# A change to a kernel

A Trainium2 kernel in raw Bass. Each change is traced through the code before it is run; then its result is given, and at the end why.

## The inputs

From the reference program:

~~~python
D_MODEL = 1024
BATCH = 1
SEQ = 256
DEPTH = 2
DEC_BATCH = 8
DEC_SEQ = 16
PAST_LEN = 512
CHUNK = 64
N_A_LAYERS = DEPTH // 2
N_B_LAYERS = DEPTH - N_A_LAYERS
RWKV_HEAD = 64
RWKV_HEADS = D_MODEL // RWKV_HEAD
DECAY_LORA = 64
AAA_LORA = 64
GATE_LORA = 128
GN_EPS = 64e-5
DIFF_HEADS = 8
DIFF_DH = D_MODEL // (2 * DIFF_HEADS)
ROT_DIM = DIFF_DH // 4
ROPE_THETA = 500000.0
Q_BLOCK = 128
SUBLN_EPS = 1e-5
PEER_HEADS = 8
PEER_KEYS = 128
PEER_EXPERTS = PEER_KEYS * PEER_KEYS
PEER_DKEY = 256
PEER_DHALF = PEER_DKEY // 2
PEER_TOPK = 16
PEER_ROWS = 64
DN_ALPHA = (2.0 * DEPTH) ** 0.25
DN_BETA = (8.0 * DEPTH) ** -0.25
LN_EPS = 1e-5
kernel_name = "yoco_rwkv7_diffattn_peer_stream_step"
F32 = jnp.float32
~~~

The reference program's inputs, by name, type and shape:

~~~text
x_prompt: float32 [1, 256, 1024]
x_sample: float32 [8, 16, 1024]
state_wkv: float32 [1, 8, 16, 64, 64]
state_shift: float32 [1, 8, 1, 1024]
cache_k: float32 [8, 512, 8, 2, 64]
cache_v: float32 [8, 512, 8, 128]
rwkv_mu: float32 [1, 6, 1024]
rwkv_w_rkv: float32 [1, 3, 1024, 1024]
rwkv_w0: float32 [1, 1024]
rwkv_w1: float32 [1, 1024, 64]
rwkv_w2: float32 [1, 64, 1024]
rwkv_a0: float32 [1, 1024]
rwkv_a1: float32 [1, 1024, 64]
rwkv_a2: float32 [1, 64, 1024]
rwkv_g1: float32 [1, 1024, 128]
rwkv_g2: float32 [1, 128, 1024]
rwkv_k_k: float32 [1, 1024]
rwkv_k_a: float32 [1, 1024]
rwkv_r_k: float32 [1, 16, 64]
rwkv_lnx_g: float32 [1, 1024]
rwkv_lnx_b: float32 [1, 1024]
rwkv_w_out: float32 [1, 1024, 1024]
w_kv: float32 [1024, 2048]
diff_w_q: float32 [1, 1024, 1024]
diff_lambda: float32 [1, 4, 64]
diff_subln_g: float32 [1, 128]
diff_w_o: float32 [1, 1024, 1024]
ln_mix_g: float32 [2, 1024]
ln_mix_b: float32 [2, 1024]
ln_ffn_g: float32 [2, 1024]
ln_ffn_b: float32 [2, 1024]
peer_w_query: float32 [2, 1024, 2048]
peer_sub_keys: float32 [2, 2, 128, 128]
peer_u: float32 [2, 16384, 1024]
peer_v: float32 [2, 16384, 1024]
~~~

## The kernel

This version passes the check below. Parts that the changes do not touch are left out, as marked.

~~~python
import math
from contextlib import ExitStack, contextmanager
import numpy as np
import concourse.bass as bass
from concourse import mybir
F32 = mybir.dt.float32
U32 = mybir.dt.uint32
I32 = mybir.dt.int32
ALU = mybir.AluOpType
ACT = mybir.ActivationFunctionType
AX = mybir.AxisListType
P = 128
D = 1024
KD = D // P
# ... lines 15 to 18 left out
TOK = TILES * P
L = 16
NCH = P // L
H, N = 16, 64
# ... lines 23 to 36 left out
    at, where = 0, {}
# ... lines 38 to 75 left out
    def by(self, n=1):
        self.made += n
        return self.sem, n
    def at(self, n):
        return self.sem, self.base + n
# ... lines 81 to 89 left out
    def sig(self, name):
        if name not in self.signals:
            self.signals[name] = Signal(self.ctx, self.nc, name)
        return self.signals[name]
# ... lines 94 to 105 left out
    before = [s.made for s in counted]
# ... lines 107 to 126 left out
class Operands:
    NAMES = ("a", "r", "B", "k", "v", "e_end", "B_end", "K_end")
    def __init__(self, core, ctx, name, parts, side="left"):
        self.core = core
# ... lines 131 to 142 left out
    def at(self, name, cols):
        part, first = divmod(cols.start, HALF)
        return self.tile[:, part, self.NAMES.index(name), first:first + cols.stop - cols.start]
def rwkv_operands(core, io):
# ... lines 147 to 149 left out
    with ExitStack() as ctx:
# ... lines 151 to 158 left out
        xT, dxT = sb("xT", [P, KD, TOK + DEC_BATCH]), sb("dxT", [P, KD, TOK])
        mixed = sb("mixed", [P, 2, KD, TOK])
# ... lines 161 to 163 left out
        hidden = sb("hidden", [P, TOK])
# ... lines 165 to 186 left out
        with nc.Block(no_gpsimd_drain=True) as block:
# ... lines 188 to 242 left out
            def _(pe):
# ... lines 244 to 246 left out
                def lora(m):
# ... lines 248 to 250 left out
                    out = aux[0:n, "wag".index(m) % 2, 0:TOK]
# ... lines 252 to 300 left out
                for i in range(KD):
# ... lines 302 to 305 left out
                    pe.transpose(aux[:, i % 2, TOK:TOK + DEC_BATCH], shift_rows[:, i * P:(i + 1) * P],
# ... lines 307 to 328 left out
            def _(act):
# ... lines 330 to 332 left out
                def inner(m, f):
# ... lines 334 to 337 left out
                    act.activation(hidden[0:n, :], aux[0:n, i % 2, 0:TOK], f).then_inc(*hid_done.by())
# ... lines 339 to 355 left out
                for i in range(KD):
                    act.wait_ge(*xT_psum.at(i + 1))
                    act.copy(xT[:, i, :], aux[:, i % 2, 0:TOK + DEC_BATCH]).then_inc(*xT_done.by())
# ... lines 359 to 396 left out
            def _(dve):
                own = in_order(dve, dve_steps)
                s_cur = xT[:, :, SEQ:TOK].rearrange("p k (b s) -> p k b s", s=DEC_SEQ)
                s_dx = dxT[:, :, SEQ:TOK].rearrange("p k (b s) -> p k b s", s=DEC_SEQ)
                wide = lambda x: x.unsqueeze(2).broadcast_to([P, H, N])
                def mix(m):
# ... lines 403 to 405 left out
                    for i in range(KD):
                        c = PLAN[j][1] * KD + i
                        ins = dve.scalar_tensor_tensor(mixed[:, j % 2, i, :], dxT[:, i, :], mu_cols[:, c:c + 1], xT[:, i, 0:TOK], ALU.mult, ALU.add)
# ... lines 409 to 466 left out
                own(dve.tensor_tensor(s_dx[:, :, :, 0], xT[:, :, TOK:], s_cur[:, :, :, 0], ALU.subtract))
# ... lines 468 to 489 left out
def wkv_chunks(core, ops, w, t):
# ... lines 491 to 495 left out
    with ExitStack() as ctx:
# ... lines 497 to 521 left out
        with nc.Block(no_gpsimd_drain=True) as block:
# ... lines 523 to 527 left out
            def _(pe):
# ... lines 529 to 556 left out
                def squares(g, out, left, right):
                    for h in range(GH):
                        mm = pe.matmul(bank[out][:, h * P:(h + 1) * P], left[:, h], right[:, h])
# ... lines 560 to 612 left out
                for g in range(NG + 1):
                    front, b = g < NG, g - 1
                    back = b >= 0
                    if front:
                        features(g)
                    if back:
# ... lines 619 to 622 left out
                    if back:
# ... lines 624 to 626 left out
                    if back:
# ... lines 628 to 630 left out
                    if back:
# ... lines 632 to 634 left out
                    if back:
# ... lines 636 to 638 left out
                    if back:
# ... lines 640 to 642 left out
                    if back:
# ... lines 644 to 646 left out
                    if back:
                        state_terms(b, 1)
            @block.scalar
            def _(act):
# ... lines 651 to 656 left out
                for g in range(NG + 1):
                    front, b = g < NG, g - 1
                    back = b >= 0
# ... lines 660 to 674 left out
                    if back:
# ... lines 676 to 680 left out
                    if back:
# ... lines 682 to 684 left out
                    if back:
                        terms(b, 1)
            @block.vector
            def _(dve):
# ... lines 689 to 711 left out
                for g in range(NG + 1):
                    front, b = g < NG, g - 1
                    back = b >= 0
                    if back:
# ... lines 716 to 721 left out
                    if back:
# ... lines 723 to 725 left out
                    if back:
# ... lines 727 to 731 left out
                    if back:
# ... lines 733 to 773 left out
def wkv_states(core, io, w, t, beside):
# ... lines 775 to 778 left out
    PAIRS, PH2 = H // 2, H // 4
    half = lambda r: slice(r * N, (r + 1) * N)
    with ExitStack() as ctx:
        Yt = ctx.enter_context(nc.sbuf_tensor(f"Yt_{t}", [P, PAIRS, P], F32))
# ... lines 783 to 787 left out
        before = lambda c, q: start[:, q // PH2, c, q % PH2, :] if sample else G[:, c, q, :]
# ... lines 789 to 963 left out
def layer_norm_roots(core, act, mv, rstd, tiles=range(TILES)):
# ... lines 965 to 967 left out
def project_and_norm(core, io, actT, weight, layer, name, tiles):
    nc = core.nc
    with ExitStack() as ctx:
# ... lines 971 to 980 left out
        with nc.Block(no_gpsimd_drain=True) as block:
            @block.sync
            def _(sp):
                for k in range(KD // 2):
                    sp.dma_start(wt[:, 2 * k:2 * k + 2, :], weight[k]).then_inc(*pn_w[k].by(16))
# ... lines 986 to 1032 left out
                dve.wait_ge(*lam_exp.at(1))
                own(dve.tensor_tensor(neg_lam[:], dot[:, 1:2], dot[:, 0:1], ALU.subtract))
                own(dve.tensor_scalar(neg_lam[:], neg_lam[:], -LAM_INIT, None, ALU.add))
        core.end_stage()
def top16(dve, steps, passed, values, places, source):
    own = in_order(dve, steps)
    dve.sem_inc(*passed.by())
    for v, s in zip(values, source):
        ins = dve.max(v[:, 0:8], s)
    own(ins)
    dve.sem_inc(*passed.by())
    for v, p, s in zip(values, places, source):
        dve.max_index(p[:, 0:8], v[:, 0:8], s)
    for v, s in zip(values, source):
        ins = dve.match_replace(s, v[:, 0:8], s, -3.0e38)
    own(ins)
    dve.sem_inc(*passed.by())
    for v, s in zip(values, source):
        ins = dve.max(v[:, 8:16], s)
    own(ins)
    dve.sem_inc(*passed.by())
    for v, p, s in zip(values, places, source):
        ins = dve.max_index(p[:, 8:16], v[:, 8:16], s)
    own(ins)
class Picks:
    HC = 2 * PH
    GROUP = 4
    def __init__(self, core, ctx, scores, layer):
        def sb(name, shape, dt=F32):
            return ctx.enter_context(core.nc.sbuf_tensor(f"pk_{name}_{layer}", shape, dt))
        HC = self.HC
        self.core, self.scores = core, scores
        self.best, self.best_at = sb("best", [P, TILES, HC, PTOP]), sb("best_at", [P, TILES, HC, PTOP], U32)
        self.best_at_f = sb("best_at_f", [P, HC, PTOP])
        self.top, self.top_at = sb("top", [P, PH, PTOP]), sb("top_at", [P, PH, PTOP], U32)
        self.found, self.gate, self.norm = sb("found", [P, 2, SLOTS]), sb("gate", [P, SLOTS]), sb("norm", [P, PH])
        self.gates = self.gate[:].rearrange("p (h k) -> p h k", k=PTOP)
        self.steps, self.passed = core.sig("choose_steps"), core.sig("passed")
        self.gate_arg, self.gate_exp, self.picked, self.turned = (core.sig(n) for n in ("gate_arg", "gate_exp", "picked", "turned"))
    def best_of(self, dve, t, group):
        heads = range(group * self.GROUP, (group + 1) * self.GROUP)
        top16(dve, self.steps, self.passed, [self.best[:, t, m, :] for m in heads],
              [self.best_at[:, t, m, :] for m in heads], [self.scores[:, t, m, :] for m in heads])
    def choose(self, dve, t):
        core, own = self.core, in_order(dve, self.steps)
        best, best_at, best_at_f, top, top_at, found = self.best[:, t], self.best_at[:, t], self.best_at_f, self.top, self.top_at, self.found
        digit, digit_f = (x.rearrange("p (c m) k -> p c (m k)", c=2) for x in (best_at, best))
        cand = self.scores[:, t].rearrange("p (h c) k -> p h (c k)", c=2)
        heads4 = [P, PH, PTOP, PTOP]
        two = best.rearrange("p (h c) k -> p h c k", c=2)
        dve.tensor_copy(best_at_f[:], best_at)
        own(dve.tensor_tensor(cand.rearrange("p h (i j) -> p h i j", j=PTOP), two[:, :, 0, :].unsqueeze(3).broadcast_to(heads4),
                              two[:, :, 1, :].unsqueeze(2).broadcast_to(heads4), ALU.add))
        top16(dve, self.steps, self.passed, [top[:, h, :] for h in range(PH)], [top_at[:, h, :] for h in range(PH)], [cand[:, h, :] for h in range(PH)])
        flat = top_at[:].rearrange("p h k -> p (h k)")
        dve.tensor_scalar(digit[:, 0, :], flat, 4, None, ALU.logical_shift_right)
        own(dve.tensor_scalar(digit[:, 1, :], flat, 15, None, ALU.bitwise_and))
        if t > 0:
            dve.wait_ge(*self.turned.at(t))
        own(dve.tensor_tensor(self.gates, top[:], top[:, :, 0:1].broadcast_to([P, PH, PTOP]), ALU.subtract))
        dve.sem_inc(*self.gate_arg.by())
        own(dve.tensor_copy(digit_f, digit))
        two_at = best_at_f[:].rearrange("p (h c) k -> p h c k", c=2)
        hot = cand.rearrange("p h (k j) -> p (h k) j", j=PTOP)
        hot4 = hot.rearrange("p (h k) j -> p h k j", k=PTOP)
        for c in range(2):
            own(dve.tensor_tensor(hot, core.const("iota").unsqueeze(1).broadcast_to([P, SLOTS, PTOP]),
                                  digit_f[:, c, :].unsqueeze(2).broadcast_to([P, SLOTS, PTOP]), ALU.is_equal))
            own(dve.tensor_tensor(hot4, hot4, two_at[:, :, c, :].unsqueeze(2).broadcast_to(heads4), ALU.mult))
            own(dve.tensor_reduce(found[:, c, :], hot, AX.X, ALU.add))
        dve.wait_ge(*self.gate_exp.at(t + 1))
        own(dve.tensor_reduce(self.norm[:], self.gates, AX.X, ALU.add))
        own(dve.reciprocal(self.norm[:], self.norm[:]))
        own(dve.tensor_tensor(self.gates, self.gates, self.norm[:].unsqueeze(2).broadcast_to([P, PH, PTOP]), ALU.mult))
        dve.sem_inc(*self.picked.by())
    def exponent(self, act, t):
        act.wait_ge(*self.gate_arg.at(t + 1))
        act.activation(self.gate[:], self.gate[:], ACT.Exp).then_inc(*self.gate_exp.by())
def experts(core, io, layer, xT):
    nc = core.nc
# ... lines 1113 to 1125 stand in the diff
        ring = sb("ring", [P, PLACES, 2 * D])
        area = sb("scores", [P, TILES * HC * PK])
        scores = area[:].rearrange("p (t m k) -> p t m k", t=TILES, m=HC)
        picks_in = area[:].rearrange("p (b q x) -> p b q x", b=2, q=QUARTERS)
        staging = sb("staging", [P, 2 * PK * QUARTER])
        picks_out = staging[:].rearrange("p (b i w) -> p b i w", b=2, i=PK)
        qT = staging[:, 0:8 * TOK].rearrange("p (m t) -> p m t", m=8)
        g, b, res = (staging[:, i * D:(i + 1) * D] for i in range(3))
        weight = sb("weight", [P, W_PLACES, CHUNK, TOK])
        keysT = sb("keysT", [P, 2, P])
        hot_a, hot_b = sb("hot_a", [P, 2, FOUR, P]), sb("hot_b", [P, 2, FOUR, P])
        slots = sb("slots", [P, 2, 3, P])
        stats, mv, rstd = sb("stats", [P, 2, 6]), sb("mv", [P, 2]), sb("rstd", [P, 1])
        acc = ctx.enter_context(nc.psum_tensor(f"ex_acc_{layer}", [P, 2 * TILES, HALF], F32))
        work = ctx.enter_context(nc.psum_tensor(f"ex_work_{layer}", [P, 2, HALF], F32))
        picks = Picks(core, ctx, scores, layer)
        came = [core.sig(f"loaded{i}") for i in range(PLACES)]
        keys_in, vec_in = core.sig("keys_in"), core.sig("vectors_in")
        q_psum, q_done, s_psum, s_done = core.sig("rows_psum"), core.sig("rows_copied"), core.sig("s_psum"), core.sig("ps_done")
        d_psum, d_done, v_psum, weighed = core.sig("dots_psum"), core.sig("dots_done"), core.sig("rows_summed"), core.sig("weighed")
# ... lines 1146 to 1164 stand in the diff
            freed.append(q_psum.at(2 * i + 2))
        U_PIECE, V_PIECE = {}, {}
        def expect_u(pair):
            U_PIECE[pair] = len(pieces)
            pieces.append(io["expert_u"][layer, pair])
            freed.append(d_psum.at(2 * pair + 2))
        def expect_v(at, pair):
            V_PIECE[at] = len(pieces)
            pieces.append(io["expert_v"][layer, pair])
            freed.append(v_psum.at(2 * at + 2))
        PAIRS = CHUNK // 2
        for pair in range(EARLY * PAIRS):
            expect_u(pair)
        for n in range(CHUNKS):
# ... lines 1179 to 1185 stand in the diff
        def sets_ahead(block):
            return [SETS * t + PER_BLOCK * (block - s) + i for t, s in enumerate(START) if s <= block < s + SETS // PER_BLOCK for i in range(PER_BLOCK)]
        with nc.Block(no_gpsimd_drain=True) as block:
            @block.sync
            def _(sp):
                loaded = [0]
                def load(upto):
                    for n in range(loaded[0], upto):
                        if n >= PLACES:
# ... lines 1195 to 1220 stand in the diff
                picks_of(1)
                for n in range(CHUNKS):
# ... lines 1223 to 1230 stand in the diff
                    for t in range(TILES):
                        sp.wait_ge(*normed.at(t + 1))
                        sp.dma_start(row_tile(io["y_prompt"], io["y_sample"], t), core.x_tok[:, t, :]).then_inc(*core.sig("stored").by(16))
                    sp.wait_ge(*core.sig("stored").at(16 * TILES))
            @block.tensor
            def _(pe):
                def key_products(q):
                    pe.wait_ge(*q_done.at(4 * q + 4))
                    if q == 0:
                        pe.wait_ge(*keys_in.at(16))
                    for t in range(TILES):
                        n = TILES * q + t
                        if n >= 6:
                            pe.wait_ge(*s_done.at(n - 5))
                        for m in range(4 * q, 4 * q + 4):
                            mm = pe.matmul(acc[:, n % 6, (m % 4) * P:(m % 4 + 1) * P], qT[:, m % 8, t * P:(t + 1) * P], keysT[:, m % 2, :])
                        mm.then_inc(*s_psum.by())
                def dots(i):
                    if i % 2 == 0:
                        pe.wait_ge(*ready(U_PIECE[i // 2]))
                    if i >= 2:
                        pe.wait_ge(*d_done.at(i - 1))
                    else:
                        pe.wait_ge(*q_done.at(HC))
                    u = tile(U_PIECE[i // 2]).rearrange("p (b k e) -> p b k e", b=2, k=KD)[:, i % 2]
                    for k in range(KD):
                        mm = pe.matmul(work[:, i % 2, 0:TOK], u[:, k, :], xT[:, k, :], start=(k == 0), stop=(k == KD - 1))
                    mm.then_inc(*d_psum.by())
                def turn_slots(t):
                    pe.wait_ge(*picks.picked.at(t + 1))
                    if t > 0:
                        pe.wait_ge(*turn_done.at(t))
                    for i, src in enumerate((picks.found[:, 0, :], picks.found[:, 1, :], picks.gate[:])):
                        mm = pe.transpose(acc[:, 0, i * P:(i + 1) * P], src, ident)
                    mm.then_inc(*picks.turned.by())
                def spread(n):
                    pe.wait_ge(*a_hot.at(n + 1))
                    pe.wait_ge(*b_hot.at(n + 1))
                    if n >= 5:
                        pe.wait_ge(*p_done.at(n - 4))
                    for i in range(FOUR):
                        mm = pe.matmul(acc[:, 1 + n % 5, i * P:(i + 1) * P], hot_a[:, n % 2, i, :], hot_b[:, n % 2, i, :])
                    mm.then_inc(*p_psum.by())
                def rows(n, i):
                    at = n * CHUNK + i
                    if i % 2 == 0:
                        pe.wait_ge(*ready(V_PIECE[at // 2]))
                    pe.wait_ge(*weighed.at(at + 1))
                    v = tile(V_PIECE[at // 2])[:, i % 2 * D:(i % 2 + 1) * D]
                    for t in range(TILES):
                        for h in range(2):
                            mm = pe.matmul(acc[:, 2 * t + h, :], weight[:, place(n), i, t * P:(t + 1) * P], v[:, h * HALF:(h + 1) * HALF],
                                           start=(at == 0), stop=(at == CHUNK * CHUNKS - 1))
                    mm.then_inc(*v_psum.by())
                for m in range(HC):
                    if m % 2 == 0:
                        pe.wait_ge(*ready(m // 2))
                    if m >= 2:
                        pe.wait_ge(*q_done.at(m - 1))
                    w = tile(m // 2).rearrange("p (k n) -> p k n", k=KD)
                    for k in range(KD):
                        mm = pe.matmul(work[:, m % 2, 0:TOK], w[:, k, (m % 2) * P:(m % 2 + 1) * P], xT[:, k, :], start=(k == 0), stop=(k == KD - 1))
                    mm.then_inc(*q_psum.by())
                    if m % 4 == 0 and m > 0:
                        key_products(m // 4 - 1)
                key_products(HC // 4 - 1)
                for i in range(EARLY * CHUNK):
                    if i + 2 in START:
                        turn_slots(START.index(i + 2))
                    for n in sets_ahead(i):
                        spread(n)
                    dots(i)
                pe.wait_ge(*p_done.at(SETS * TILES))
                for n in range(CHUNKS):
                    for i in range(CHUNK):
                        if EARLY + n < CHUNKS:
                            dots((EARLY + n) * CHUNK + i)
                        rows(n, i)
            @block.scalar
            def _(act):
                def copy_scores(q):
                    for t in range(TILES):
                        n = TILES * q + t
                        act.wait_ge(*s_psum.at(n + 1))
                        act.copy(scores[:, t, 4 * q:4 * q + 4, :].rearrange("p m k -> p (m k)"), acc[:, n % 6, :]).then_inc(*s_done.by())
# ... lines 1316 to 1325 stand in the diff
                    act.wait_ge(*picks.turned.at(t + 1))
                    if t >= 2:
                        act.wait_ge(*a_hot.at(SETS * (t - 1)))
                        act.wait_ge(*b_hot.at(SETS * (t - 1)))
                    act.copy(slots[:, t % 2].rearrange("p i w -> p (i w)"), acc[:, 0, 0:3 * P]).then_inc(*turn_done.by())
                def keep(n):
                    quarter, at = divmod(n, QUARTER // FOUR)
                    buf = quarter % 2
                    if at == 0 and quarter >= 2:
                        act.wait_ge(*p_out[buf].at(16 * (quarter // 2)))
                    act.wait_ge(*p_psum.at(n + 1))
                    act.copy(picks_out[:, buf, :, FOUR * at:FOUR * (at + 1)].rearrange("p i w -> p w i"),
                             acc[:, 1 + n % 5, :].rearrange("p (w i) -> p w i", w=FOUR)).then_inc(*p_done.by())
                    if at == QUARTER // FOUR - 1:
                        act.wait_ge(*p_done.at(n + 1))
                        act.dma_start(core.picks[quarter], picks_out[:, buf].rearrange("p i w -> p (i w)")).then_inc(*p_out[buf].by(16))
                for m in range(HC):
                    act.wait_ge(*q_psum.at(m + 1))
                    if m >= 8 and m % 4 == 0:
                        act.wait_ge(*s_psum.at(TILES * (m // 4 - 1)))
                    act.copy(qT[:, m % 8, :], work[:, m % 2, 0:TOK]).then_inc(*q_done.by())
                    if m % 4 == 0 and m > 0:
                        copy_scores(m // 4 - 1)
                copy_scores(HC // 4 - 1)
                for i in range(EARLY * CHUNK):
                    if i + 3 in START:
                        picks.exponent(act, START.index(i + 3))
                    if i + 2 in START:
                        copy_slots(START.index(i + 2))
                    for n in sets_ahead(i):
                        keep(n)
                    gelu(i)
                for i in range(EARLY * CHUNK, CHUNKS * CHUNK):
                    gelu(i)
                layer_norm_roots(core, act, mv, rstd)
            @block.vector
            def _(dve):
                own = in_order(dve, dve_steps)
                for q in range(HC // 4):
                    for t in range(TILES):
                        dve.wait_ge(*s_done.at(TILES * q + t + 1))
                        picks.best_of(dve, t, q)
                keys = core.const("keys_iota")
                for t in range(TILES):
                    picks.choose(dve, t)
                    dve.wait_ge(*turn_done.at(t + 1))
                    first, gate = slots[:, t % 2, 0], slots[:, t % 2, 2]
                    for n in range(SETS * t, SETS * (t + 1)):
                        if n >= 2:
                            dve.wait_ge(*p_psum.at(n - 1))
                        for i in range(FOUR):
                            w = n % SETS * FOUR + i
                            ins = dve.tensor_scalar(hot_b[:, n % 2, i, :], keys, first[:, w:w + 1], gate[:, w:w + 1], ALU.is_equal, ALU.mult)
# ... lines 1379 to 1389 stand in the diff
                dve.wait_ge(*v_psum.at(CHUNK * CHUNKS))
                for t in range(TILES):
                    x = core.x_tok[:, t, :]
                    own(dve.scalar_tensor_tensor(res, x, ALPHA, acc[:, 2 * t:2 * t + 2, :].rearrange("p h n -> p (h n)"), ALU.mult, ALU.add))
                    layer_norm_steps(core, dve, own, res, x, g, b, stats, mv, rstd, t + 1)
                    dve.sem_inc(*normed.by())
            @block.gpsimd
            def _(pool):
                keys = core.const("keys_iota")
                for t in range(TILES):
                    pool.wait_ge(*turn_done.at(t + 1))
                    second = slots[:, t % 2, 1]
                    for n in range(SETS * t, SETS * (t + 1)):
                        if n >= 2:
                            pool.wait_ge(*p_psum.at(n - 1))
                        for i in range(FOUR):
                            w = n % SETS * FOUR + i
                            ins = pool.tensor_scalar(hot_a[:, n % 2, i, :], keys, second[:, w:w + 1], None, ALU.is_equal)
                        ins.then_inc(*a_hot.by())
        core.end_stage()
def attention_projections(core, io, xT, tok):
    nc = core.nc
    names = "kvq"
    with ExitStack() as ctx:
        def sb(name, shape, dt=F32):
            return ctx.enter_context(nc.sbuf_tensor(f"ap_{name}", shape, dt))
        PLACES = 6
        ring = sb("ring", [P, PLACES, 2 * D])
        rot = sb("rot", [P, 4, 2 * DH, ROT // 2])
        acc = ctx.enter_context(nc.psum_tensor("ap_acc", [P, 2 * TILES, HALF], F32))
        came = [core.sig(f"loaded{i}") for i in range(PLACES)]
        w_used, full, free, dve_steps = core.sig("w_used"), core.sig("acc_full"), core.sig("acc_free_act"), core.sig("dve_steps")
        turned, stored = core.sig("rotated"), core.sig("kv_out")
        PAIRS = KD // 2
        def store(sp, i, t):
            n = names[i]
            tail = "h c d -> (b s) (h c d)" if n == "k" else "h e -> (b s) (h e)"
            rows = io[f"cache_{n}_{'p' if t < 2 else 's'}"].rearrange("b s " + tail)
            sp.dma_start(rows[t * P:(t + 1) * P, :] if t < 2 else rows, tok[n][:, t, :]).then_inc(*stored.by(16))
        with nc.Block(no_gpsimd_drain=True) as block:
            @block.sync
            def _(sp):
                for n in range(3 * PAIRS):
                    if n >= PLACES:
                        sp.wait_ge(*w_used.at(n - PLACES + 1))
                    sp.dma_start(ring[:, n % PLACES], io["kvq_by_pair"][n].rearrange("p a b -> p (a b)")).then_inc(*came[n % PLACES].by(16))
                for t in range(TILES):
                    sp.wait_ge(*turned.at(t + 1))
                    store(sp, 0, t)
                    sp.wait_ge(*free.at(2 * (TILES + t) + 2))
                    store(sp, 1, t)
                sp.wait_ge(*stored.at(16 * 2 * TILES))
            @block.tensor
            def _(pe):
                for i in range(3):
                    for t in range(TILES):
                        for k in range(KD):
                            n = i * PAIRS + k // 2
                            if t == 0 and k % 2 == 0:
                                pe.wait_ge(*came[n % PLACES].at(16 * (n // PLACES + 1)))
                            for h in range(2):
                                if k == 0 and i > 0:
                                    pe.wait_ge(*free.at(2 * TILES * (i - 1) + 2 * t + h + 1))
                                mm = pe.matmul(acc[:, 2 * t + h, :], xT[:, k, t * P:(t + 1) * P], ring[:, n % PLACES, k % 2 * D + h * HALF:k % 2 * D + (h + 1) * HALF],
                                               start=(k == 0), stop=(k == KD - 1))
                                if k == KD - 1:
                                    mm.then_inc(*full.by())
                            if t == TILES - 1 and k % 2 == 1 and k < KD - 1:
                                mm.then_inc(*w_used.by())
                    pe.wait_ge(*full.at(2 * TILES * (i + 1)))
                    pe.sem_inc(*w_used.by())
            @block.scalar
            def _(act):
                for i in range(3):
                    for t in range(TILES):
                        for h in range(2):
                            act.wait_ge(*full.at(2 * (TILES * i + t) + h + 1))
                            act.copy(tok[names[i]][:, t, h * HALF:(h + 1) * HALF], acc[:, 2 * t + h, :]).then_inc(*free.by())
            @block.vector
            def _(dve):
# ... lines 1470 to 1582 left out
def sample_attention(core, io, qT, kT, v_tok, oT, neg_lam):
# ... lines 1584 to 1591 left out
    with ExitStack() as ctx:
# ... lines 1593 to 1595 left out
        order = [("k", 0), ("k", 1)]
        for b in range(1, DEC_BATCH):
            order += [("k", 2 * b), ("k", 2 * b + 1), ("v", 2 * b - 2), ("v", 2 * b - 1)]
        order += [("v", 2 * DEC_BATCH - 2), ("v", 2 * DEC_BATCH - 1)]
        place = {key: n for n, key in enumerate(order)}
        came = [core.sig(f"loaded{i}") for i in range(PLACES)]
        piece = lambda n, i: ring[:, place[n, i] % PLACES].rearrange("p (j e) -> p j e", e=HALF)
        ready = lambda n, i: came[place[n, i] % PLACES].at(16 * (place[n, i] // PLACES + 1))
# ... lines 1604 to 1618 left out
        with nc.Block(no_gpsimd_drain=True) as block:
            @block.sync
            def _(sp):
                for j, (n, i) in enumerate(order):
                    if j >= PLACES:
                        sp.wait_ge(*freed(*order[j - PLACES]))
# ... lines 1625 to 1766 left out
        core.end_stage()
def head_norm(core, io, oT):
    nc = core.nc
    flat = oT[:].rearrange("p h t -> p (h t)")
    PARTS = DH * TOK // HALF
    with ExitStack() as ctx:
        def sb(name, shape, dt=F32):
            return ctx.enter_context(nc.sbuf_tensor(f"hn_{name}", shape, dt))
        sq, ones, gain = sb("sq", [P, PARTS, HALF]), sb("ones", [P, P]), sb("gain", [P, 1])
        bank = [ctx.enter_context(nc.psum_tensor(f"hn_b{i}", [P, HALF], F32)) for i in range(PARTS)]
        hn_in, hn_sq, hn_sum, hn_inv, hn_root = (core.sig(n) for n in ("vectors_in", "squares", "rows_psum", "inverses", "rows_copied"))
        dve_steps = core.sig("dve_steps")
        cols = [slice(i * HALF, (i + 1) * HALF) for i in range(PARTS)]
        with nc.Block(no_gpsimd_drain=True) as block:
            @block.sync
            def _(sp):
                sp.dma_start(gain[:], io["diff_subln_g"].rearrange("a (p e) -> (a p) e", e=1)).then_inc(*hn_in.by(16))
            @block.tensor
            def _(pe):
                for i in range(PARTS):
                    pe.wait_ge(*hn_sq.at(i + 1))
                    pe.matmul(bank[i][:], ones[:], sq[:, i, :]).then_inc(*hn_sum.by())
            @block.scalar
            def _(act):
                for i in range(PARTS):
                    act.wait_ge(*hn_inv.at(i + 1))
                    act.activation(sq[:, i, :], sq[:, i, :], ACT.Sqrt).then_inc(*hn_root.by())
            @block.vector
            def _(dve):
                own = in_order(dve, dve_steps)
                own(dve.memset(ones[:], 1.0))
                for i in range(PARTS):
                    dve.tensor_tensor(sq[:, i, :], flat[:, cols[i]], flat[:, cols[i]], ALU.mult).then_inc(*hn_sq.by())
                dve.wait_ge(*hn_in.at(16))
                own(dve.tensor_scalar(gain[:], gain[:], 1.0 - LAM_INIT, None, ALU.mult))
                for i in range(PARTS):
                    dve.wait_ge(*hn_sum.at(i + 1))
                    own(dve.tensor_scalar(sq[:, i, :], bank[i][:], 1.0 / P, SUBLN_EPS, ALU.mult, ALU.add))
                    own(dve.reciprocal(sq[:, i, :], sq[:, i, :]))
                    dve.sem_inc(*hn_inv.by())
                for i in range(PARTS):
                    dve.wait_ge(*hn_root.at(i + 1))
                    own(dve.scalar_tensor_tensor(flat[:, cols[i]], flat[:, cols[i]], gain[:, 0:1], sq[:, i, :], ALU.mult, ALU.mult))
        core.end_stage()
def attention(core, io, neg_lam):
    nc = core.nc
    with ExitStack() as ctx:
        def sb(name, shape):
            return ctx.enter_context(nc.sbuf_tensor(f"at_{name}", shape, F32))
        oT, v_tok = sb("oT", [P, DH, TOK]), sb("v_tok", [P, TILES, D])
        with ExitStack() as turned:
            kT, qT = (turned.enter_context(nc.sbuf_tensor(f"at_{n}T", [P, DH, TOK], F32)) for n in "kq")
            with ExitStack() as plain:
                xT = plain.enter_context(nc.sbuf_tensor("at_xT", [P, KD, TOK], F32))
                tok = {n: plain.enter_context(nc.sbuf_tensor(f"at_tok_{n}", [P, TILES, D], F32)) for n in "kq"}
                tok["v"] = v_tok
                to_features(core, core.x_tok, xT, "at_x", TILES)
                attention_projections(core, io, xT, tok)
                to_features(core, tok["k"], kT, "at_k", TILES)
                to_features(core, tok["q"], qT, "at_q", TILES)
            for t in range(TILES - 1):
                prompt_attention(core, t, qT, kT, v_tok, oT, neg_lam)
            sample_attention(core, io, qT[:, :, SEQ:], kT[:, :, SEQ:], v_tok[:, TILES - 1, :], oT[:, :, SEQ:], neg_lam)
        head_norm(core, io, oT)
        project_and_norm(core, io, oT, io["out_by_pair"], 1, "diff", TILES)
INS = ["x_prompt", "x_sample", "state_shift",
       "rwkv_mu", "rwkv_w_rkv", "rwkv_w0", "rwkv_w1", "rwkv_w2", "rwkv_a0", "rwkv_a1", "rwkv_a2",
       "rwkv_g1", "rwkv_g2", "rwkv_k_k", "rwkv_k_a", "rwkv_r_k", "rwkv_lnx_g", "rwkv_lnx_b",
       "diff_lambda", "diff_subln_g",
       "ln_mix_g", "ln_mix_b", "ln_ffn_g", "ln_ffn_b"]
OUTS = {"y_prompt": (1, SEQ, D), "y_sample": (DEC_BATCH, DEC_SEQ, D),
        "wkv_p": (2, P, H // 4 * N), "shift_p": (1, 1, 1, D),
        "cache_k_p": (1, SEQ, DH, 2, DD), "cache_v_p": (1, SEQ, DH, 2 * DD),
        "wkv_s": (2, P, NCH * H // 4 * N), "shift_s": (1, DEC_BATCH, 1, D),
        "cache_k_s": (DEC_BATCH, DEC_SEQ, DH, 2, DD), "cache_v_s": (DEC_BATCH, DEC_SEQ, DH, 2 * DD)}
def program(nc, io, stages=99):
    with ExitStack() as ctx:
        core = Core(nc, ctx)
        core.where, width = constant_layout()
        core.constants = ctx.enter_context(nc.sbuf_tensor("constants_sb", [P, width], F32))
# ... lines 1847 to 1853 stand in the diff
        with ExitStack() as rwkv:
            gated = rwkv.enter_context(nc.sbuf_tensor("gated_wkv", [P, TILES, D], F32))
            time_mixing(core, io, gated)
            mixT = rwkv.enter_context(nc.sbuf_tensor("mixT", [P, KD, TOK], F32))
            to_features(core, gated, mixT, "rwkv", TILES)
            project_and_norm(core, io, mixT, io["mix_by_pair"], 0, "rwkv", TILES)
        mixing_weight(core, io, neg_lam)
        for layer in range(2):
            if layer == 1:
                attention(core, io, neg_lam)
            with ExitStack() as mixer:
                xT = mixer.enter_context(nc.sbuf_tensor(f"ex_xT_{layer}", [P, KD, TOK], F32))
                to_features(core, core.x_tok, xT, f"ex_{layer}", TILES)
                experts(core, io, layer, xT)
def kernel(**inputs):
    import concourse.bacc as bacc
    from concourse.bass_utils import run_bass_kernel_spmd
    nc = bacc.Bacc("TRN2", target_bir_lowering=False, num_devices=1)
    arrays, io = {}, {}
    def put(name, a):
        arrays[f"in_{name}"] = np.ascontiguousarray(a)
        io[name] = nc.dram_tensor(f"in_{name}", a.shape, F32, kind="ExternalInput").ap()
    for name in INS:
        put(name, np.asarray(inputs[name]))
    past = np.asarray(inputs["cache_k"]).reshape(DEC_BATCH, PAST, 2, 4, P).transpose(0, 2, 4, 3, 1)
    put("past_k", past)
    past = np.asarray(inputs["cache_v"]).reshape(DEC_BATCH, PAST // P, P, 2, HALF).transpose(0, 3, 2, 1, 4)
    put("past_v", past)
    by_pair = lambda w: w.reshape(-1, 2, P, D).transpose(0, 2, 1, 3)
    w_kv = np.asarray(inputs["w_kv"])
    put("kvq_by_pair", by_pair(np.concatenate([w_kv[:, 0:D], w_kv[:, D:], np.asarray(inputs["diff_w_q"])[0]], 0)))
    put("mix_by_pair", by_pair(np.asarray(inputs["rwkv_w_out"])[0]))
    states = np.asarray(inputs["state_wkv"]).reshape(DEC_BATCH, 2, H // 4, 2, N, N)
    put("states_turned", states.transpose(1, 3, 5, 0, 2, 4).reshape(2, P, -1))
    put("out_by_pair", by_pair(np.asarray(inputs["diff_w_o"])[0]))
    put("query_by_head", np.asarray(inputs["peer_w_query"]).reshape(2, KD, P, PH, 2 * P).transpose(0, 3, 2, 1, 4))
    put("keys_turned", np.asarray(inputs["peer_sub_keys"]).transpose(0, 3, 1, 2))
    pairs = PK // 2
    put("expert_u", np.asarray(inputs["peer_u"]).reshape(2, pairs, 2, P, KD, P).transpose(0, 1, 5, 2, 4, 3).reshape(2, pairs, P, 2 * D))
    put("expert_v", np.asarray(inputs["peer_v"]).reshape(2, pairs, 2, P, D).transpose(0, 1, 3, 2, 4).reshape(2, pairs, P, 2 * D))
    put("constants", shape_constants())
    for name, shape in OUTS.items():
        io[name] = nc.dram_tensor(f"out_{name}", shape, F32, kind="ExternalOutput").ap()
    program(nc, io)
    r = run_bass_kernel_spmd(nc, [arrays], core_ids=[0])
    out = {name: r.results[0][f"out_{name}"] for name in OUTS}
    for name, b in (("wkv_p", 1), ("wkv_s", DEC_BATCH)):
        out[name] = np.asarray(out[name]).reshape(2, 2, N, b, H // 4, N).transpose(3, 0, 4, 1, 5, 2).reshape(1, b, H, N, N)
    return tuple(out[name] for name in OUTS)
~~~

## The check

Each version is built for the chip and then run in the instruction-level simulator with its race detector on. The run must end, and the outputs must be finite and agree with the reference within bounds. A version can fail by a data race, a semaphore race, a deadlock, NaN or inf, wrong values, a read of memory that it has not written, or a refusal by the build. The simulator fills memory that was never written with NaN and refuses most reads of bytes that still belong to an earlier tile. The race detector takes semaphore waits and drains, with what follows from them, as order. Queue order serves between TensorE's matmuls and transposes, except in the row-tile case below; on another engine it does not order a compute instruction's write after an earlier compute instruction's read, whatever the distance. It also counts as data races, when nothing orders them, two engines on one PSUM bank and 32-partition quadrant, reads included; two matmuls from different row tiles of one tiling mode into one bank and quadrant; and two Pool instructions in which different Q7 cores both read or both write the same 16 partitions, the cores being counted from each operand's start partition. A wait on an engine's compute instruction covers its earlier compute instructions. Most reads of SBUF or PSUM bytes last written under another tensor's name are refused, padding included.

## Change 1, to the kernel above

~~~diff
--- before.py
+++ after.py
@@ -1113,13 +1113,12 @@
     ident = core.const("ident")
     HC = 2 * PH
     CHUNK, CHUNKS = 8, EXPERTS // P // 8
-    EARLY, SPILLED, W_PLACES = 10, 6, 5
+    EARLY, W_PLACES = 4, 5
     PLACES = 4
     QUARTER, FOUR = 32, 4
     QUARTERS = TOK // QUARTER
-    SETS, PER_BLOCK = P // FOUR, 4
-    START = (28, 46, 64)
-    order = list(range(SPILLED, CHUNKS)) + list(range(SPILLED))
+    SETS, PER_BLOCK = P // FOUR, 8
+    START = (20, 24, 28)
     with ExitStack() as ctx:
         def sb(name, shape, dt=F32):
             return ctx.enter_context(nc.sbuf_tensor(f"ex_{name}_{layer}", shape, dt))
@@ -1146,19 +1145,9 @@
         turn_done, a_hot, b_hot = core.sig("turn_done"), core.sig("a_hot"), core.sig("b_hot")
         p_psum, p_done = core.sig("picks_psum"), core.sig("picks_done")
         p_out, p_in = [core.sig(f"picks_out{i}") for i in range(2)], [core.sig(f"picks_in{i}") for i in range(2)]
-        w_moved = [core.sig(f"weights_moved{i}") for i in range(W_PLACES)]
         dve_steps, normed = core.sig("dve_steps"), core.sig("normed")
         core.sig("ln_var"), core.sig("ln_rstd")
-        place = lambda n: (n + SPILLED) % W_PLACES
-        moves = [0] * W_PLACES
-        left, back = {}, {}
-        for c in range(SPILLED):
-            moves[c % W_PLACES] += 1
-            left[c] = w_moved[c % W_PLACES].at(16 * moves[c % W_PLACES])
-        for r in range(SPILLED):
-            p = (CHUNKS + r) % W_PLACES
-            moves[p] += 1
-            back[r] = w_moved[p].at(16 * moves[p])
+        place = lambda n: n % W_PLACES
         pieces, freed = [], []
         for i in range(PH):
             pieces.append(io["query_by_head"][layer, i].rearrange("p a b -> p (a b)"))
@@ -1179,7 +1168,7 @@
             for j in range(PAIRS):
                 if EARLY + n < CHUNKS:
                     expect_u((EARLY + n) * PAIRS + j)
-                expect_v(n * PAIRS + j, order[n] * PAIRS + j)
+                expect_v(n * PAIRS + j, n * PAIRS + j)
         tile = lambda n: ring[:, n % PLACES]
         ready = lambda n: came[n % PLACES].at(16 * (n // PLACES + 1))
         first_v = V_PIECE[0] - 1
@@ -1195,26 +1184,16 @@
                             sp.wait_ge(*freed[n - PLACES])
                         sp.dma_start(tile(n), pieces[n]).then_inc(*came[n % PLACES].by(16))
                     loaded[0] = upto
-                def spill(c):
-                    sp.wait_ge(*d_done.at(CHUNK * (c + 1)))
-                    sp.dma_start(core.spilled_weights[c], weight[:, c % W_PLACES]).then_inc(*w_moved[c % W_PLACES].by(16))
-                def reload(r):
-                    sp.wait_ge(*left[r])
-                    sp.wait_ge(*v_psum.at(CHUNK * (CHUNKS + r - W_PLACES - SPILLED + 1)))
-                    p = (CHUNKS + r) % W_PLACES
-                    sp.dma_start(weight[:, p], core.spilled_weights[r]).then_inc(*w_moved[p].by(16))
                 def picks_of(n):
                     if n >= 2:
                         sp.wait_ge(*weighed.at(CHUNK * (n - 1)))
-                    c = order[n]
+                    c = n
                     sp.dma_start(picks_in[:, n % 2], core.picks[:, :, c * CHUNK * QUARTER:(c + 1) * CHUNK * QUARTER].rearrange("q j x -> j q x")).then_inc(*p_in[n % 2].by(16))
                 load(PLACES)
                 sp.dma_start(keysT[:], io["keys_turned"][layer]).then_inc(*keys_in.by(16))
                 load(PH)
                 for c in range(EARLY):
                     load(PH + PAIRS * (c + 1))
-                    if 1 <= c <= SPILLED:
-                        spill(c - 1)
                 sp.wait_ge(*p_out[0].at(16 * QUARTERS // 2))
                 sp.wait_ge(*p_out[1].at(16 * QUARTERS // 2))
                 picks_of(0)
@@ -1223,8 +1202,6 @@
                     load(V_PIECE[PAIRS * n + PAIRS - 1] + 1)
                     if n + 2 < CHUNKS:
                         picks_of(n + 2)
-                    if 6 <= n < 6 + SPILLED:
-                        reload(n - 6)
                 sp.dma_start(g, io["ln_ffn_g"][layer:layer + 1, :].broadcast_to([P, D])).then_inc(*vec_in.by(16))
                 sp.dma_start(b, io["ln_ffn_b"][layer:layer + 1, :].broadcast_to([P, D])).then_inc(*vec_in.by(16))
                 if layer == 1:
@@ -1316,10 +1293,7 @@
                 def gelu(i):
                     c = i // CHUNK
                     if c >= W_PLACES and i % CHUNK == 0:
-                        if c - W_PLACES < SPILLED:
-                            act.wait_ge(*left[c - W_PLACES])
-                        else:
-                            act.wait_ge(*v_psum.at(CHUNK * (c - W_PLACES - SPILLED + 1)))
+                        act.wait_ge(*v_psum.at(CHUNK * (c - W_PLACES + 1)))
                     act.wait_ge(*d_psum.at(i + 1))
                     act.activation(weight[:, c % W_PLACES, i % CHUNK, :], work[:, i % 2, 0:TOK], ACT.Gelu).then_inc(*d_done.by())
                 def copy_slots(t):
@@ -1379,11 +1353,8 @@
                         ins.then_inc(*b_hot.by())
                 for n in range(CHUNKS):
                     dve.wait_ge(*p_in[n % 2].at(16 * (n // 2 + 1)))
-                    if order[n] < SPILLED:
-                        dve.wait_ge(*back[order[n]])
                     for i in range(CHUNK):
-                        if order[n] >= SPILLED:
-                            dve.wait_ge(*d_done.at(order[n] * CHUNK + i + 1))
+                        dve.wait_ge(*d_done.at(n * CHUNK + i + 1))
                         w = weight[:, place(n), i, :].rearrange("p (q x) -> p q x", q=QUARTERS)
                         dve.tensor_tensor(w, w, picks_in[:, n % 2, :, i * QUARTER:(i + 1) * QUARTER], ALU.mult).then_inc(*weighed.by())
                 dve.wait_ge(*vec_in.at(32))
@@ -1847,7 +1818,6 @@
         core.operands = nc.dram_tensor("operands", [TILES, P, 2, len(Operands.NAMES), HALF], F32, kind="Internal").ap()
         core.gates = nc.dram_tensor("gates", [TILES, P, 2, 2, HALF], F32, kind="Internal").ap()
         core.picks = nc.dram_tensor("picks", [12, P, PK * 32], F32, kind="Internal").ap()
-        core.spilled_weights = nc.dram_tensor("spilled_weights", [6, P, 8, TOK], F32, kind="Internal").ap()
         rwkv_operands(core, io)
         core.x_tok = ctx.enter_context(nc.sbuf_tensor("x_tok", [P, TILES, D], F32))
         neg_lam = ctx.enter_context(nc.sbuf_tensor("neg_lam", [P, 1], F32))
~~~

### Trace

1. Hunks in order.
- Constants: EARLY 10 to 4, SPILLED and `order` go, PER_BLOCK 4 to 8, START (28, 46, 64) to (20, 24, 28). This moves the blocks at which PE and ACT handle slots and sets.
- Signals: `w_moved`, `left`, `back` and `moves` go; `place` becomes `n % W_PLACES`.
- Pieces: `expect_v` takes chunks in natural order.
- SP: `spill`, `reload` and their calls go; `picks_of` uses `c = n`.
- ACT: `gelu` waits on `v_psum.at(CHUNK * (c - W_PLACES + 1))` for every c >= 5.
- DVE: the weighing loop always waits on `d_done`, never on `back`.
- `program`: the DRAM tensor `spilled_weights` goes.

2. Leftover names. Do the printed lines still use a removed one? `spill`, `reload`, `left`, `back`, `order`, `SPILLED` and `w_moved` appear only in removed lines of `experts`. `sample_attention` has its own `order`. SBUF does not grow: `weight` keeps [P, 5, 8, 384]. Nothing new is refused by size or operand kind.

3. Weight places. Can `gelu` overwrite a place still in use? Chunk 5 writes place 0, held by chunk 0. At i = 40 it waits on `v_psum.at(8)`, the eighth `rows` of chunk 0, after all its weighing (`rows` waits on `weighed.at(at + 1)`). PE runs n = 0 as `dots(32)`, `rows(0,0)` up to `dots(39)`, `rows(0,7)`, so v_psum reaches 8 before `dots(40)` at n = 1. In the middle, c = 10 waits on v_psum 48, the end of chunk 5, and `dots(80)` runs at n = 6 after that. The last, c = 15, waits on 88, the end of chunk 10, and its dots run at n = 11. Reuse is ordered and can be met, if the run gets there.

4. Ring order. PH = 8 query pieces, then 16 early u pieces (EARLY * PAIRS = 4 * 4), then alternating u and v. PE takes `dots(32)` with u16, then `rows(0,0)` with v0, which matches. SP loads up to piece 24 early, and each place's release is a PE signal that comes earlier in PE's stream than the piece's use. No cycle arises here from the ring. After that SP waits on `p_out` for all quarters, which needs every `keep`.

5. Set schedule. With SETS = 32 and PER_BLOCK = 8, each tile spans 4 blocks: tile 0 blocks 20 to 23, tile 1 24 to 27, tile 2 28 to 31. EARLY * CHUNK = 32, so block 31 is the last, and all 96 sets are covered. Set numbers: block 20 gives 0 to 7, block 21 gives 8 to 15, block 23 gives 24 to 31, block 24 gives 32 to 39.
Other trips tied to START: `picks.exponent` at i = 17, 21, 25 on ACT; `copy_slots` and `turn_slots` at i = 18, 22, 26. For tiles 1 and 2 these now fall inside the previous tile's blocks. The question is whether they need work which those blocks have yet to do.

6. First tile by hand. DVE runs `picks.choose(dve, 0)`, raising `gate_arg` to 1. ACT at i = 17 does `exponent(act, 0)`, `gate_exp` becomes 1, and DVE raises `picked` to 1. PE at i = 18 does `turn_slots(0)`, and `turned` becomes 1. ACT at i = 18 does `copy_slots(0)`, and `turn_done` becomes 1. DVE and Pool pass `turn_done.at(1)` and begin the sets. This trip closes.

7. Block 20. PE spreads sets 0 to 7. `spread(5)` waits on `p_done.at(1)`, and ACT's `keep(0)` onwards supplies it, so p_psum = 8 and p_done = 8. `dots(20)` and `gelu(20)` follow. The first two `picks_out` quarters need no `p_out` wait, since that applies only from quarter 2. Block 20 completes.

8. Block 21 on ACT. The loop first tests `if i + 3 in START`: 24 is there, at index 1, so `picks.exponent(act, 1)` runs `act.wait_ge(*self.gate_arg.at(t + 1))`, needing gate_arg = 2. ACT waits here before the `keep` calls of sets 8 to 15, and p_done stays at 8 until then.
Who raises gate_arg to 2? Only `dve.sem_inc(*self.gate_arg.by())` in `choose(dve, 1)`. On DVE that call comes after the whole loop `for n in range(SETS * t, SETS * (t + 1))` with t = 0, that is after `hot_b` for sets 0 to 31. Each set n >= 2 first does `dve.wait_ge(*p_psum.at(n - 1))`; set 31 needs p_psum = 30.

9. Block 21 on PE. `spread(n)` with n >= 5 waits on `p_done.at(n - 4)`. With p_done at 8, n = 12 passes and n = 13 needs 9. PE stops at `spread(13)` with p_psum = 13.
DVE then: set 14 needs p_psum 13 and passes; set 15 needs 14 and stops. Pool stops at set 15 by its same wait.

10. Could anything else break the cycle? ACT waits for gate_arg 2 from DVE; DVE waits for p_psum 14 from PE; PE waits for p_done 9 from ACT. `p_done` is raised only by `keep`, `p_psum` only by `spread`, `gate_arg` only in `choose`. Each of these engines runs its program in order, so no later line on it can supply the value. SP is on its `p_out` waits and raises none of the three. Is some slack from `.at` possible? `at` is base plus n, and the base shifts increments and waits of one stage alike, so the counts stand.

11. Check against the kernel before the change. There START = (28, 46, 64) with 4 sets per block puts tile 0 in blocks 28 to 35, and `exponent(1)` at i = 43. All 32 sets had been kept by then, so DVE could reach `choose(1)`. The gap of 18 blocks between starts against 8 used was the room; now 4 blocks are used and the gap is 4, while `exponent` comes three blocks ahead. Even without the ACT stop, PE's `turn_slots(1)` at i = 22 would wait on `picked.at(2)` with only 16 sets spread, which DVE could not pass either.

12. Something earlier? Could a race or refused read surface before block 21? The sets' `picks_out` writes overlay `qT`, both in `staging`. ACT's `keep(0)` waits on `p_psum.at(1)`, which is raised by a PE instruction after every `key_products`; a wait on an engine's compute instruction covers its earlier compute instructions, so that reuse is ordered. Set products use acc banks 1 to 5, and `spread` follows `a_hot`, which hangs on `turn_done`, `picked` and `best_of`, whose `s_done` waits cover ACT's score copies. Bank 0 for `turn_slots(0)` is likewise behind `picked`. The removed spill only took away accesses. No earlier fault is found.

13. Weighing. The ring, the weight places and the natural chunk order trace well. The three-engine cycle at block 21 in the first `experts` stage depends on counts and program order only, so it holds on every schedule. The forecast is that the kernel stops there, before any output of the experts is produced.

Verdict before the run: it deadlocks (chance of passing: 2 in 100).

### Result

The version deadlocked.

~~~text
DeadlockException: Deadlock detected!
simulate(): machine quiescent with 54 timeline(s) still parked — deadlock:
  core 0 I-10393: parked on SemWait { wait: SyncWait { sync_type: semaphore, id: 207, ant_name: Some("picks_psum"), wait_mode: sem_ge_imm, wait_value: Some(14), wait_reg: None }, receive_overhead_ns: 35 }
  core 0 I-5009: parked on SemWait { wait: SyncWait { sync_type: semaphore, id: 200, ant_name: Some("dots_psum"), wait_mode: sem_ge_imm, wait_value: Some(22), wait_reg: None }, receive_overhead_ns: 0 }
  core 0 I-5774: parked on SemWait { wait: SyncWait { sync_type: semaphore, id: 208, ant_name: Some("picks_done"), wait_mode: sem_ge_imm, wait_value: Some(9), wait_reg: None }, receive_overhead_ns: 29 }
[cut]
~~~

## Trying a fix

Steps 8 to 10 found it. `picks_psum` 14 is DVE's or Pool's set 15, `picks_done` 9 is PE's `spread(13)`, and `dots_psum` 22 is SP's ring wait; ACT's wait is cut. START must put each tile's `exponent`, three blocks ahead, after the previous tile's four blocks: gaps of seven.

~~~diff
--- before.py
+++ after.py
@@ -1119,5 +1119,5 @@
     QUARTERS = TOK // QUARTER
     SETS, PER_BLOCK = P // FOUR, 8
-    START = (20, 24, 28)
+    START = (14, 21, 28)
     with ExitStack() as ctx:
         def sb(name, shape, dt=F32):
~~~

Tile 0 fills blocks 14 to 17, and `exponent(act, 1)` comes at 18; tile 1 fills 21 to 24, and `exponent(act, 2)` comes at 25. Every set of the earlier tile is then kept, so DVE can reach the next `choose`. Tile 2 still ends at block 31, covering all 96 sets. No size changes. The remaining risk is a fault in the later weighing or reuse of `weight` that the deadlock hid; the printed counts show none. Chance of passing: 91 in 100.

The patched version passed the check.

The run confirms that gaps of seven blocks end the deadlock, and that the counts after it hold in the simulator; the patched version was not run on a chip. The patch cures the fault and keeps the 8 sets per block and the lowered `EARLY`. It gives up the late start of tiles 0 and 1. A gap of seven is the least that serves with 8 sets per block. Wider gaps also close, as long as the last tile still ends by block 31 and the first starts at block 3 or later, so that its `exponent` is reached.

## Why change 1 failed

An engine runs its program in order, so a lead step must not wait for a value that hangs on its own later lines. `if i + 3 in START` stands ahead of `keep` in ACT's loop, and `choose` for the next tile stands behind DVE's whole set loop. Before the change the gap between starts far exceeded the blocks used plus the lead.

A chip would hang too (not run): the Trainium skill's page on debugging hangs names unsatisfiable semaphore waits as a cause.

The trace in hindsight. Steps 8 and 9 decided it.

Step 10 is false in "SP is on its `p_out` waits". Loading piece 22 waits on `freed[18]`, the release of pair 10, while `d_psum` stands at 21, so SP had not reached those waits. The cycle is unaffected.

Step 2 is too wide if read over the whole program: `back` and `left` are also local names in `wkv_chunks`, harmlessly.

Step 11's second stop, `turn_slots(1)` at block 22, is absent from the patched version, where it comes at block 19, after tile 0's last set. The trace's findings that ring order and weight places are sound are borne out by the patched version.

To carry over. When start blocks of a software pipeline are moved closer, check on every in-order engine that what a lead step of the next tile waits for (here three blocks ahead) does not need lines that stand after that step. A gap of the blocks used plus the lead is enough, here 4 + 3. A smaller gap serves only where the buffers let the other engines finish the tile without the lines still to come on the waiting engine; here, with 8 sets in the last block, they do not.
